# A change to a kernel

A Trainium2 kernel in Tile. Each change is traced through the code before it is run; then its result is given, and at the end why.

## The inputs

From the reference program:

~~~python
D_MODEL = 1024
BATCH = 1
SEQ = 1024
DEPTH = 2
GRID_W = 64
CTX_LEN = 256
HEAD_DIM = 64
RWKV_HEADS = 6
GQA_Q_HEADS = 6
GQA_KV_HEADS = 2
GQA_REP = GQA_Q_HEADS // GQA_KV_HEADS
NA_HEADS = 4
RWKV_W = RWKV_HEADS * HEAD_DIM
GQA_W = GQA_Q_HEADS * HEAD_DIM
GQA_KV_W = GQA_KV_HEADS * HEAD_DIM
NA_W = NA_HEADS * HEAD_DIM
D_MIX = RWKV_W + GQA_W + NA_W
DECAY_RANK = 32
ICLR_RANK = 32
RWKV_CONV_W = 3 * RWKV_W + 2 * DECAY_RANK + 2 * ICLR_RANK
RWKV_SPLIT = (RWKV_W, 2 * RWKV_W, 3 * RWKV_W, 3 * RWKV_W + 2 * DECAY_RANK)
_SPLIT_SIZES = (RWKV_CONV_W, RWKV_W, GQA_W, GQA_KV_W, GQA_KV_W, GQA_W, NA_W, NA_W, NA_W, NA_W)
D_IN = sum(_SPLIT_SIZES)
SPLIT_POINTS = tuple(int(s) for s in np.cumsum(_SPLIT_SIZES)[:-1])
Q_BLOCK = 128
NA_WIN_ROWS = 8
NA_WIN_COLS = 16
ROPE_THETA = 10000.0
DEEPNORM_ALPHA = (2 * DEPTH) ** 0.25
DEEPNORM_BETA = (8 * DEPTH) ** -0.25
LN_EPS = 1e-5
RMS_EPS = 1e-6
GN_EPS = 64e-5
kernel_name = 'hymba_style_rwkv7_gqa_natten_dit'
def setup_inputs(seed: int = 0) -> dict:
    key = jax.random.key(seed)
    ks = jax.random.split(key, 24)
    def n(k, shape):
        return jax.random.normal(k, shape, jnp.float32)
    inv_d = D_MODEL ** -0.5
    return {
        'x': n(ks[0], (BATCH, SEQ, D_MODEL)),
        'c': n(ks[1], (BATCH, D_MODEL)),
        'ctx': n(ks[2], (BATCH, CTX_LEN, D_MODEL)),
        'c_ctx': n(ks[3], (D_MODEL,)),
        'w_mod': n(ks[4], (DEPTH, D_MODEL, 3 * D_MODEL)) * (0.5 * inv_d),
        'b_mod': 0.01 * n(ks[5], (DEPTH, 3 * D_MODEL)),
        'w_in': n(ks[6], (DEPTH, D_MODEL, D_IN)) * inv_d,
        'w_out': n(ks[7], (DEPTH, D_MIX, D_MODEL)) * (DEEPNORM_BETA * D_MIX ** -0.5),
        'rwkv_conv': jnp.array([0.25, 0.5, 0.25], jnp.float32)[None, :, None]
                     + 0.05 * n(ks[8], (DEPTH, 3, RWKV_CONV_W)),
        'decay_w0': n(ks[9], (DEPTH, 2, RWKV_W)),
        'decay_w2': 0.1 * n(ks[10], (DEPTH, 2, DECAY_RANK, RWKV_W)),
        'iclr_a0': 0.5 * n(ks[11], (DEPTH, 2, RWKV_W)),
        'iclr_a2': 0.1 * n(ks[12], (DEPTH, 2, ICLR_RANK, RWKV_W)),
        'rwkv_k_k': 0.85 + 0.05 * n(ks[13], (DEPTH, RWKV_W)),
        'rwkv_k_a': 1.0 + 0.05 * n(ks[14], (DEPTH, RWKV_W)),
        'rwkv_r_k': 0.1 * n(ks[15], (DEPTH, RWKV_HEADS, HEAD_DIM)),
        'rwkv_gn_g': 1.0 + 0.05 * n(ks[16], (DEPTH, RWKV_W)),
        'rwkv_gn_b': 0.01 * n(ks[17], (DEPTH, RWKV_W)),
        'gqa_q_norm': 1.0 + 0.05 * n(ks[18], (DEPTH, HEAD_DIM)),
        'gqa_k_norm': 1.0 + 0.05 * n(ks[19], (DEPTH, HEAD_DIM)),
        'na_rpb': 0.1 * n(ks[20], (DEPTH, NA_HEADS, 2 * NA_WIN_ROWS - 1, 2 * NA_WIN_COLS - 1)),
        'ln_g': 1.0 + 0.05 * n(ks[21], (DEPTH, D_MODEL)),
        'ln_b': 0.01 * n(ks[22], (DEPTH, D_MODEL)),
    }
def setup_inputs(seed=0):
    import zlib
    import numpy as np
    out = dict(_drawn_inputs(seed))
    spreads = {}
    factors = {'ctx': 8.0,
     'c_ctx': 5.728,
     'b_mod': 8.0,
     'decay_w2': 8.0,
     'iclr_a0': 3.971,
     'iclr_a2': 4.967,
     'rwkv_k_k': 29.394,
     'rwkv_k_a': 8.0,
     'rwkv_r_k': 2.894,
     'rwkv_gn_g': 8.0,
     'rwkv_gn_b': 64.0,
     'gqa_q_norm': 8.0,
     'gqa_k_norm': 8.0,
     'na_rpb': 64.0,
     'ln_b': 3.888}
    for name, (base, spread) in spreads.items():
        noise = np.random.default_rng([zlib.crc32(name.encode()), seed]).standard_normal(out[name].shape)
        drawn = base * np.exp(spread * noise) if base else spread * noise
        out[name] = __import__('jax').numpy.asarray(drawn.astype(out[name].dtype))
    for name, factor in factors.items():
        out[name] = (out[name] * factor).astype(out[name].dtype)
    return out
~~~

## The kernel

This version passes the check below. Parts that the changes do not touch are left out, as marked.

~~~python
from contextlib import ExitStack
import numpy as np
import concourse.bass as bass
import concourse.tile as tile
from concourse import mybir
F32 = mybir.dt.float32
F32R = mybir.dt.float32r
AF = mybir.ActivationFunctionType
ALU = mybir.AluOpType
AX = mybir.AxisListType
PSUM = bass.MemoryType.PSUM
DRAM = bass.MemoryType.DRAM
D = 1024
T = 1280
# ... lines 15 to 34 left out
def body(tc, a):
    nc = tc.nc
    st = ExitStack()
    const = st.enter_context(tc.tile_pool(name="const", bufs=1))
# ... lines 39 to 152 left out
        with tc.high_priority(offset=200):
            return sw, wp, load()
    def layer_proj(l, hd, fw, lay, mid):
# ... lines 156 to 161 left out
        lay.update(lowrank(l, const, s2.enter_context(tc.tile_pool(name=f"aw{l}", bufs=1, reuse_waits="tile"))))
# ... lines 163 to 390 left out
    def h_first(hd):
        sw, wp, load = first_weights(0, later=True)
        with ExitStack() as es:
            wq = es.enter_context(tc.tile_pool(name="wm", bufs=3, reuse_waits="tile"))
            xp = es.enter_context(tc.tile_pool(name="xs", bufs=3, reuse_waits="tile"))
            es.enter_context(tc.tile_pool(name="pn", bufs=4, space=PSUM))
# ... lines 397 to 430 left out
    def lowrank(l, pool, apool):
        zw = [pool.tile([98, 384], F32R, tag=f"zw{d}", name=f"zw{d}") for d in range(2)]
        aw = [apool.tile([96, 384], F32R, tag=f"aw{d}", name=f"aw{d}") for d in range(2)]
        with tc.tile_pool(name=f"lr{l}", bufs=2) as lp:
# ... lines 435 to 447 left out
        return dict(zw=zw, aw=aw)
# ... lines 449 to 452 left out
    NW = T // 128
# ... lines 454 to 457 left out
    def rwkv(l, lay):
# ... lines 459 to 488 left out
        mark = {}
        def behind(ins, eng):
            if eng in mark:
                follow(ins, mark[eng])
        def wave_pre(w):
            dc = r2.tile([128, 2, 4, 3], F32, tag="dc", name="dc", bufs=4)
            prep[w] = dict(dc=dc, d=[], g=[])
            for d in range(2):
                t0 = 128 * wave_block(w, d)
                need_r = not (last and t0 < TC)
                ld = {}
                for nm, ix in (("r", 0), ("kk", 1), ("kd", 2 + d), ("bd", 4 + d)):
                    if nm == "r" and not need_r:
                        continue
                    t = r3.tile([128, 3, 128], F32, tag="ld" + nm, name="ld" + nm, bufs=2 if nm == "r" else 1)
                    nc.sync.dma_start(out=t, in_=rw_d[ix, :, :, t0:t0 + 128].rearrange("c p t -> p c t"))
                    ld[nm] = t
                ps = pa.tile([128, 384], F32, tag="pp", name="psz")
                zs = r2.tile([98, 128], F32R, tag="zs", name="zs")
                nc.gpsimd.dma_start(out=zs, in_=zs_d[d, :, t0:t0 + 128])
                nc.tensor.matmul(out=ps, lhsT=zs, rhs=zw[d], start=True, stop=True)
                th = r3.tile([128, 384], F32, tag="th", name="th")
                nc.scalar.activation(out=th, in_=ps, func=AF.Tanh, scale=0.5)
                nc.vector.tensor_scalar(out=th, in0=th, scalar1=1.0, scalar2=None, op0=ALU.add)
                cu = pa.tile([128, 3, 4, 32], F32, tag="pp", name="pcu")
                for c in range(3):
                    nc.tensor.matmul(out=cu[:, c], lhsT=th[:, 128 * c:128 * c + 128], rhs=tri[:, d], start=True, stop=True)
                lp = r2.tile([128, 3, 4, 33], F32, tag="lp", name="lp")
                iv = r3.tile([128, 3, 4, 32], F32, tag="iv", name="iv")
                o = 1 - d
                nc.gpsimd.memset(lp[:, :, :, 32 * d:32 * d + 1], 1.0)
                nc.scalar.activation(out=lp[:, :, :, o:o + 32], in_=cu, func=AF.Exp, scale=-0.5 * EM05)
                nc.scalar.activation(out=iv, in_=cu, func=AF.Exp, scale=0.5 * EM05)
                nc.scalar.copy(dc[:, d], lp[:, :, :, 32 * o:32 * o + 1].rearrange("p c j o -> p (j o) c"))
                kb = r2.tile([128, 3, 4, 64], F32, tag="kb", name="kb", bufs=2)
                v4 = lambda t: t.rearrange("p c (j t) -> p c j t", t=32)
                nc.vector.tensor_tensor(out=kb[:, :, :, 32 * d:32 * d + 32], in0=v4(ld["kd"]), in1=iv, op=ALU.mult)
                nc.gpsimd.tensor_tensor(out=kb[:, :, :, 32 - 32 * d:64 - 32 * d], in0=v4(ld["bd"]), in1=iv, op=ALU.mult)
                g = G[(2 * w + d) % 6]
                for p in range(2):
                    rs_ = slice(64 * p, 64 * p + 64)
                    gv = g[rs_, :, :, p, :].rearrange("q j c f -> q c j f")
                    nc.gpsimd.memset(g[64 - 64 * p:128 - 64 * p, :, :, p, 0:64 if need_r else 32], 0.0)
                    nc.gpsimd.tensor_tensor(out=gv[:, :, :, 0:32], in0=v4(ld["kk"])[rs_], in1=lp[rs_, :, :, d:d + 32], op=ALU.mult)
                    if need_r:
                        nc.gpsimd.tensor_tensor(out=gv[:, :, :, 32:64], in0=v4(ld["r"])[rs_], in1=lp[rs_, :, :, o:o + 32], op=ALU.mult)
                prep[w]["g"].append(g)
                prep[w]["d"].append((kb, 64 if need_r else 32))
        def wave_low(w):
            for d in range(2):
                for p in range(2):
                    q = QSA[d][p]
                    nc.sync.dma_start(out=ls_d[w % 2, q:q + 32], in_=prep[w]["g"][d][q:q + 32, :, :, p, 0:32])
            for d in range(2):
                for p in range(2):
                    q = QSA[d][p]
                    for b in range(2):
                        ln = 64 * d + 24 * (1 - p) + 12 * b
                        nc.sync.dma_start(out=lin[ln:ln + 12], in_=ls_d[w % 2, q + 16 * b:q + 16 * b + 16, :, :, 16 * b:16 * b + 16].rearrange("i j c t -> (j c) i t"))
        def wave_gram(w):
            for d in range(2):
                g, kb = prep[w]["g"][d], prep[w]["d"][d][0]
                nr = prep[w]["d"][d][1]
                for h in range(2):
                    gt = pa.tile([128, 3, 2, 64], F32, tag="pp", name="gt")
                    for c in range(3):
                        for i in range(2):
                            nc.tensor.matmul(out=gt[64 * i:64 * i + 64, c, :, :nr], lhsT=kb[:, c, 2 * h + i, :], rhs=g[:, 2 * h + i, c, :, :nr],
                                             start=True, stop=True, tile_position=(0, 64 * i))
                    for i in range(2):
                        rs_ = slice(64 * i, 64 * i + 64)
                        for p in range(2):
                            nc.vector.tensor_tensor(out=g[64 - 64 * p:128 - 64 * p, 2 * h + i, :, p, :nr], in0=gt[rs_, :, p, :nr],
                                                    in1=msk[rs_, d, :nr].unsqueeze(1).to_broadcast([64, 3, nr]), op=ALU.mult)
        def wave_kt(w):
            prep[w]["s"] = S[2 * w % 4:2 * w % 4 + 2]
            for d in range(2):
                g, kb = prep[w]["s"][d], prep[w]["d"][d][0]
                for h in range(2):
                    kt = pa.tile([128, 3, 128], F32, tag="pp", name="kt")
                    for c in range(3):
                        nc.tensor.transpose(kt[:, c, :], kb[:, c, 2 * h:2 * h + 2, :].rearrange("q j f -> q (j f)"), ident)
                    for p in range(2):
                        os_ = slice(64 - 64 * p, 128 - 64 * p)
                        for j in range(2):
                            nc.scalar.copy(g[os_, 2 * h + j, :, p, :], kt[64 * j:64 * j + 64, :, 64 * p:64 * p + 64])
        def wave_inv(w):
            nn = r2.tile([128, 16, 16], F32, tag="nn", name="nn")
            behind(nc.vector.tensor_copy(nn[0:64], lin[0:64].rearrange("p i t -> p t i")), "v")
            behind(nc.vector.tensor_copy(nn[64:128], lin[64:128]), "v")
            e = r2.tile([128, 16, 16], F32, tag="e", name="e")
            nc.gpsimd.memset(e, 0.0)
            nc.gpsimd.memset(e.rearrange("p i t -> p (i t)")[:, 0:256:17], 1.0)
            tmp_ = r2.tile([128, 64], F32, tag="tmp", name="tmp")
            for j in range(15):
                n = 15 - j
                tmp = tmp_[:, 0:n * (j + 1)].rearrange("p (n k) -> p n k", k=j + 1)
                nc.vector.tensor_tensor(out=tmp, in0=nn[:, j + 1:, j:j + 1].to_broadcast([128, n, j + 1]),
                                        in1=e[:, j:j + 1, :j + 1].to_broadcast([128, n, j + 1]), op=ALU.mult)
                nc.vector.tensor_tensor(out=e[:, j + 1:, :j + 1], in0=e[:, j + 1:, :j + 1], in1=tmp, op=ALU.subtract)
            ee = r2.tile([128, 16, 2, 16], F32, tag="nn", name="ee")
            for d in range(2):
                ls_ = slice(64 * d, 64 * d + 64)
                nc.vector.tensor_copy(ee[ls_, :, 1 - d, :], e[ls_].rearrange("p i t -> p t i"))
                nc.scalar.copy(ee[ls_, :, d, :], e[ls_])
            for d in range(2):
                for p in range(2):
                    q = QSA[d][p]
                    for b in range(2):
                        ln = 64 * d + 24 * (1 - p) + 12 * b
                        nc.sync.dma_start(
                            out=inv_d[w % 2, q + 16 * b:q + 16 * b + 16, :, :, 16 * b:16 * b + 16].rearrange("i x c t -> c (i x) t"),
                            in_=ee[ln:ln + 12].rearrange("p i x t -> p (i x) t"))
            di = r2.tile([128, 2, 4, 3, 32], F32, tag="di", name="di")
            nc.sync.dma_start(out=di.rearrange("p x j c t -> p x (j c) t"), in_=inv_d[w % 2])
            prep[w]["di"] = di
        def wave_merge(w):
            gs, di = prep[w]["g"], prep[w]["di"]
            po = di[:, 0]
            tt = r2.tile([128, 4, 3, 32], F32, tag="tt", name="tt", bufs=2)
            for x_, lhs in enumerate((None, po)):
                mg = pa.tile([128, 4, 3, 32], F32, tag="pp", name="mg")
                for j in range(4):
                    for c in range(3):
                        for d in range(2):
                            for p in range(2):
                                q = QSA[d][p]
                                nc.tensor.matmul(out=mg[q:q + 32, j, c, :], lhsT=(gs[d][q:q + 32, j, c, p, 0:32] if lhs is None else lhs[q:q + 32, j, c, :]),
                                                 rhs=di[q:q + 32, x_, j, c, :], start=True, stop=True, tile_position=(q, q))
                if lhs is None:
                    nc.vector.tensor_tensor(out=po, in0=mg, in1=omk.unsqueeze(1).unsqueeze(1).to_broadcast([128, 4, 3, 32]), op=ALU.mult)
# ... lines 620 to 626 stand in the diff
            if not (last and w < 2):
                yst = r2.tile([128, 4, 3, 64], F32, tag="yst", name="yst")
            for j in range(4):
                s = 4 * w + j
                x, xn = X[s % NX], X[(s + 1) % NX]
                jc = (j, 3 - j)
                for d in range(2):
                    t0 = 128 * wave_block(w, d) + 32 * jc[d]
                    for p in range(2):
                        q, qs = QV[d][p], QSA[d][p]
                        nc.sync.dma_start(out=x[q:q + 32, d, :, p, :],
                                          in_=vt_d[t0:t0 + 32, :].rearrange("t (c e v) -> t c e v", c=3, e=2)[:, :, p, :])
                        ms = nc.gpsimd.memset(x[qs:qs + 32, d, :, p, :], 0.0)
                for c in range(3):
                    for d in range(2):
                        for p in range(2):
                            q = QSA[d][p]
                            nc.tensor.matmul(out=rs[q:q + 32, c, :], lhsT=gs[d][:, jc[d], c, p, 0:32], rhs=x[:, d, c, p, :],
                                             start=True, stop=True, tile_position=(0, q))
                rsb = r2.tile([128, 3, 64], F32, tag="rsb", name="rsb")
                nc.scalar.copy(rsb, rs)
                for f in pend:
                    f()
                pend.clear()
                for c in range(3):
                    for d in range(2):
                        for p in range(2):
                            q = QSA[d][p]
                            nc.tensor.matmul(out=sa[q:q + 32, c, :], lhsT=tt[q:q + 32, jc[d], c, :], rhs=rsb[q:q + 32, c, :],
                                             start=True, stop=True, tile_position=(q, q))
                for d in range(2):
                    for p in range(2):
                        q = QSA[d][p]
                        eng = nc.scalar.copy if (d, p) != (1, 1) else nc.vector.tensor_copy
                        eng(x[q:q + 32, d, :, p, :], sa[q:q + 32])
                for d in range(2):
                    for c in range(3):
                        for p in range(2):
                            nc.tensor.matmul(out=z[64 * p:64 * p + 64, d, c, :], lhsT=ss[d][:, jc[d], c, p, :], rhs=x[:, d, c, p, :],
                                             start=True, stop=True, tile_position=(0, 64 * p))
                if s < 4 * NW - 1:
# ... lines 668 to 677 stand in the diff
        def out_step(w, j, x, jc, gs, yst):
            y = pa.tile([128, 3, 64], F32, tag="pp", name="py")
            for c in range(3):
                for d in range(2):
                    for p in range(2):
                        q = QSA[d][p]
                        nc.tensor.matmul(out=y[q:q + 32, c, :], lhsT=gs[d][:, jc[d], c, p, 32:64], rhs=x[:, d, c, p, :],
                                         start=True, stop=True, tile_position=(0, q))
            nc.scalar.copy(yst[:, j], y)
            if j == 3:
                for d in range(2):
                    for p in range(2):
                        q = QSA[d][p]
                        nc.sync.dma_start(out=y_d[d, 128 * w:128 * w + 128, :][:, 192 * p:192 * p + 192].rearrange("(j t) f -> t j f", t=32),
                                          in_=yst[q:q + 32].rearrange("t j c v -> t j (c v)"))
        def dcj(v, j):
            return bass.AP(tensor=v.tensor, offset=v.offset, ap=[v.ap[0], [21 - 6 * j, 2], [1, 3], [0, 64]])
        hv = lambda t: t.rearrange("p h v -> p (h v)")
        def out_load(b, odd):
            t4 = ("th", "iv") if odd else ("ldkd", "ldbd")
            if odd:
                y, yb = r3.tile([128, 6, 64], F32, tag="ldkk", name="yo", bufs=1), r2.tile([128, 6, 64], F32, tag="lp", name="yo")
            else:
                y, yb = (r3.tile([128, 6, 64], F32, tag="ldr", name="yo", bufs=2) for _ in range(2))
            bv, gt = (r3.tile([128, 3, 128], F32, tag=t, name="go", bufs=1) for t in t4)
            ts_ = slice(128 * b, 128 * b + 128)
            nc.sync.dma_start(out=hv(y), in_=y_d[0, ts_, :])
            for j in range(4):
                st_ = (7 if b < 2 else 47) - 4 * b - j
                nc.sync.dma_start(out=hv(yb)[32 * j:32 * j + 32], in_=y_d[1, 32 * st_:32 * st_ + 32, :])
            nc.sync.dma_start(out=bv, in_=rw_d[6, :, :, ts_].rearrange("c p t -> p c t"))
            nc.sync.dma_start(out=gt, in_=gate_d[0:3, :, ts_].rearrange("c p t -> p c t"))
            return ts_, y, yb, bv, gt
        def out_block(ts_, y, yb, bv, gt):
            behind(nc.gpsimd.tensor_tensor(out=y, in0=y, in1=yb, op=ALU.add), "g")
            sm = r3.tile([128, 2, 6], F32, tag="sm", name="sm")
            behind(nc.vector.tensor_reduce(out=sm[:, 0], in_=y, op=ALU.add, axis=AX.X), "v")
            nc.vector.tensor_scalar(out=sm[:, 0], in0=sm[:, 0], scalar1=-1.0 / 64, scalar2=None, op0=ALU.mult)
            nc.vector.tensor_tensor(out=y, in0=y, in1=sm[:, 0].unsqueeze(2).to_broadcast([128, 6, 64]), op=ALU.add)
            nc.scalar.activation(out=yb, in_=y, func=AF.Square)
            nc.vector.tensor_reduce(out=sm[:, 1], in_=yb, op=ALU.add, axis=AX.X)
            nc.vector.tensor_scalar(out=sm[:, 1], in0=sm[:, 1], scalar1=1.0 / 64, scalar2=GN_EPS, op0=ALU.mult, op1=ALU.add)
            nc.gpsimd.tensor_tensor(out=sm[:, 1], in0=sm[:, 1], in1=nhalf[:, 0:1].to_broadcast([128, 6]), op=ALU.pow)
            nc.vector.tensor_tensor(out=yb.rearrange("p (c e) v -> p e c v", e=2), in0=y.rearrange("p (e c) v -> p e c v", e=2),
                                    in1=sm[:, 1].rearrange("p (e c) -> p e c", e=2).unsqueeze(3).to_broadcast([128, 2, 3, 64]), op=ALU.mult)
            ps = pa.tile([128, 3, 128], F32, tag="pp", name="pso")
            for c in range(3):
                nc.tensor.transpose(ps[:, c], hv(yb)[:, 128 * c:128 * c + 128], ident)
            for c in range(3):
                nc.scalar.activation(out=y.rearrange("p (c e) v -> p c (e v)", e=2)[:, c], in_=ps[:, c], func=AF.Identity,
                                     scale=pp[:, l, PC_GG + c:PC_GG + c + 1], bias=pp[:, l, PC_GB + c:PC_GB + c + 1])
            ybc = y.rearrange("p (c e) v -> p c (e v)", e=2)
# ... lines 730 to 747 stand in the diff
                    loaded.append(out_load(waiting.pop(0), i))
        for f in pend:
            f()
        for f in loaded:
            out_block(*f)
        es.close()
    def attention(l):
        last = l == DEPTH - 1
        lo = TC if last else 0
        es = ExitStack()
        kw = dict(side="right", reuse_waits="tile")
        ap1 = es.enter_context(tc.tile_pool(name=f"at{l}", bufs=1, **kw))
        ap2 = es.enter_context(tc.tile_pool(name=f"au{l}", bufs=2, **kw))
        pst = es.enter_context(tc.tile_pool(name=f"pst{l}", bufs=2, space=PSUM, side="right"))
        py = es.enter_context(tc.tile_pool(name=f"py{l}", bufs=1, space=PSUM, side="right"))
        wn = es.enter_context(tc.tile_pool(name=f"wn{l}", bufs=1, **kw))
        ms = mod_spread(((1, 2),) if last else ((0, 2), (1, 1), (1, 0)), wn, pst)
        onec = ap1.tile([128, 32], F32, tag="onec", name="onec")
        nc.vector.memset(onec, 1.0)
        nl = [0]
        k2s = [ap1.tile([65, T], F32R, tag=f"k2{i}", name=f"k2{i}") for i in range(2)]
        for z in k2s:
            nc.vector.tensor_scalar(out=z[64:65, :], in0=ident[64:65, 0:64].unsqueeze(2).to_broadcast([1, 64, 20]), scalar1=0.0, scalar2=1.0, op0=ALU.mult, op1=ALU.add)
        nk = [0]
        def dup(src, c0=0):
            nl[0] += 1
            sg_ = ap2.tile([128, T], F32, tag="k1", name="stg") if nl[0] == 2 else ap2.tile([128, T], F32, tag="stg", name="stg", bufs=1)
            eng = nc.scalar if nl[0] <= 2 else nc.sync
            for i in range(2):
                eng.dma_start(out=sg_[64 * i:64 * i + 64, c0:], in_=src[:, c0:])
            return sg_
        def load_k(h):
            sg_ = dup(k_d[h])
            k1 = ap2.tile([128, T], F32R, tag="k1", name="k1")
            k2 = k2s[nk[0] % 2]
            nk[0] += 1
            nc.scalar.copy(k1, sg_)
            nc.gpsimd.tensor_tensor(out=k2[0:64, :], in0=sg_[0:64, :], in1=k1[0:64, :], op=ALU.subtract)
            return k1, k2
        def load_q(h):
            sg_ = dup(q_d[h], lo)
            q1 = ap2.tile([128, T], F32R, tag="q1", name="q1")
            q2 = ap2.tile([65, T], F32R, tag="q2", name="q2")
            nc.scalar.copy(q1[:, lo:], sg_[:, lo:])
            nc.scalar.copy(q2[0:64, lo:], q1[0:64, lo:])
            nc.gpsimd.tensor_tensor(out=q1[64:128, lo:], in0=sg_[64:128, lo:], in1=q1[64:128, lo:], op=ALU.subtract)
            return q1, q2
        def load_v(src, col):
            v = ap2.tile([128, 10, 64], F32, tag="v", name="v")
            nc.sync.dma_start(out=v, in_=src[:, :, col:col + 64].rearrange("j p c -> p j c"))
            return v
        def pair_max(q, k, jobs, nq, bias):
            nm = ap2.tile([128, 8], F32, tag="nm", name="nm")
            for i, job in enumerate(jobs):
                q0 = job["q0"]
                for qt in range(nq // 128):
                    qc = q0 + 128 * qt
                    pcs = job["parts"](qt)
                    mx = ap2.tile([128, 4], F32, tag="mx", name="mx", bufs=4)
                    for n_, (c0, o, bcol) in enumerate(pcs):
                        sp_ = pst.tile([128, 512], F32, tag="sm", name="sm", bufs=2)
                        nc.tensor.matmul(out=sp_[:, :o], lhsT=q[0][:, qc:qc + 128], rhs=k[0][:, c0:c0 + o], start=True, stop=True)
                        if bcol is None:
                            nc.vector.tensor_reduce(out=mx[:, n_:n_ + 1], in_=sp_[:, :o], op=ALU.max, axis=AX.X)
                        else:
                            nc.vector.tensor_tensor_reduce(out=sp_[:, :o], in0=sp_[:, :o], in1=bias[0][:, bcol:bcol + o], scale=1.0, scalar=-3.0e38,
                                                           op0=ALU.add, op1=ALU.max, accum_out=mx[:, n_:n_ + 1])
                        if n_ == len(pcs) - 1:
                            nc.vector.tensor_reduce(out=nm[:, 4 * i + qt:4 * i + qt + 1], in_=mx[:, :len(pcs)], op=ALU.max, axis=AX.X, negate=True)
                        yield
            for i, job in enumerate(jobs):
                q0 = job["q0"]
                mt = pst.tile([128, 512], F32, tag="sm", name="mt", bufs=2)
                for qt in range(nq // 128):
                    nc.tensor.matmul(out=mt[64:65, 128 * qt:128 * qt + 128], lhsT=nm[:, 4 * i + qt:4 * i + qt + 1], rhs=ident, start=True, stop=True, tile_position=(0, 64))
                nc.scalar.copy(q[1][64:65, q0:q0 + nq], mt[64:65, :nq])
                yield
        def pair_main(q, k, v, jobs, nq, och, bias, end):
            gt = ap2.tile([128, 512], F32, tag="gt", name="gtl")
            ct, cr = divmod(och, 128)
# ... lines 828 to 839 left out
            def weigh(stop=False):
                lanes = [[], []]
                for x_ in range(max(len(u[3]) for u in todo)):
                    for i, first, pt, tiles in todo:
                        t, cc, _ = tiles[x_]
# ... lines 845 to 860 left out
                todo.clear()
                after.clear()
# ... lines 863 to 949 left out
        def job(q0, steps, parts):
            return dict(q0=q0, steps=steps, parts=parts)
# ... lines 952 to 991 left out
        while True:
# ... lines 993 to 999 left out
            if cur is not None:
# ... lines 1001 to 1004 left out
                for i, _ in enumerate(pair_main(*cur, nxt is None)):
# ... lines 1006 to 1009 left out
                    if n_it >= 20 and n_it % 3 == 0:
                        next(ms, None)
# ... lines 1012 to 1014 left out
            if mg is not None:
                for _ in mg:
# ... lines 1017 to 1022 left out
        for _ in ms:
# ... lines 1024 to 1037 left out
    def out_proj(l, so, ow, x_src, x_dst, hd):
# ... lines 1039 to 1191 left out
        for _ in nm:
# ... lines 1193 to 1197 left out
    with tc.tile_pool(name="zt", bufs=1) as ztp:
# ... lines 1199 to 1250 left out
    same = (i // 32) == (j // 32)
# ... lines 1252 to 1256 left out
    of, ob = (ii >= 16) & (t < 16), (ii < 16) & (t >= 16)
# ... lines 1258 to 1288 left out
~~~

## The check

Each version is built for the chip and then run in the instruction-level simulator with its race detector on. The run must end, and the outputs must be finite and agree with the reference within bounds. A version can fail by a data race, a semaphore race, a deadlock, NaN or inf, wrong values, a read of memory that it has not written, or a refusal by the build. The simulator fills memory that was never written with NaN and refuses most reads of bytes that still belong to an earlier tile. Tile gives a tile its slot at its first write; tiles of one tag take their slots in the order in which the code first writes them, while other ready work may be reordered; a deadlock over slots is found when the kernel is built. The race detector takes semaphore waits and drains, with what follows from them, as order. Queue order serves between TensorE's matmuls and transposes, except in the row-tile case below; on another engine it does not order a compute instruction's write after an earlier compute instruction's read, whatever the distance. It also counts as data races, when nothing orders them, two engines on one PSUM bank and 32-partition quadrant, reads included; two matmuls from different row tiles of one tiling mode into one bank and quadrant; and two Pool instructions in which different Q7 cores both read or both write the same 16 partitions, the cores being counted from each operand's start partition. A wait on an engine's compute instruction covers its earlier compute instructions. Most reads of SBUF or PSUM bytes last written under another tensor's name are refused, padding included.

## Change 1, to the kernel above

~~~diff
--- before.py
+++ after.py
@@ -620,7 +620,7 @@
                 else:
                     nc.vector.tensor_tensor(out=tt, in0=mg, in1=di[:, 1], op=ALU.subtract)
             prep[w]["tt"] = tt
-        def wave_chain(w):
+        def wave_chain(w, between):
             pr = prep.pop(w)
             gs, ss, dc, tt = pr["g"], pr["s"], pr["dc"], pr["tt"]
             yst = None
@@ -668,10 +668,12 @@
                     for p in range(2):
                         o = slice(64 * p, 64 * p + 64)
                         up = nc.vector.tensor_tensor(out=xn[o, :, :, p, :], in0=z[o], in1=dcj(dc[o, 0, j], j), op=ALU.mult)
-                    if j == 1:
-                        mark.update(v=up, g=ms)
+                    mark.update(v=up, g=ms)
                 if yst is not None:
                     pend.append(lambda j=j, x=x, jc=jc: out_step(w, j, x, jc, gs, yst))
+                for f, v in between[j]:
+                    if v < NW:
+                        f(v)
             for f in pend:
                 f()
             pend.clear()
@@ -730,18 +732,22 @@
             nc.gpsimd.tensor_tensor(out=ybc, in0=ybc, in1=bv, op=ALU.add)
             nc.vector.tensor_tensor(out=ybc, in0=ybc, in1=gt, op=ALU.mult)
             nc.sync.dma_start(out=yg_d[0:3, :, ts_].rearrange("c p t -> p c t"), in_=ybc)
-        stages = dict(p=wave_pre, g=wave_gram, l=wave_low, i=wave_inv, k=wave_kt, m=wave_merge)
         waiting, loaded = [], []
-        for w in range(-3, NW):
-            if w >= 0:
-                wave_chain(w)
+        def out_blocks(_):
             for f in loaded:
                 out_block(*f)
-            loaded = []
-            for c in "ikpglm":
-                v = w + (2 if c in "ikm" else 3)
-                if 0 <= v < NW:
-                    stages[c](v)
+            loaded.clear()
+        for w in range(2):
+            wave_pre(w)
+            wave_gram(w)
+            wave_low(w)
+            if w == 0:
+                wave_inv(w)
+                wave_kt(w)
+        wave_merge(0)
+        for w in range(NW):
+            n1, n2 = w + 1, w + 2
+            wave_chain(w, (((out_blocks, 0), (wave_inv, n1), (wave_kt, n1)), ((wave_pre, n2),), ((wave_gram, n2), (wave_low, n2)), ((wave_merge, n1),)))
             waiting += (11 - w, w) if w > 5 else (0, 1) if w == 1 and not last else ()
             for i in range(2 if w > 5 else 1):
                 if waiting:
~~~

### Trace

**Step 1. Hunks in order.**
- H1: `wave_chain(w, between)` gains a tuple of per-step work. No buffer is touched.
- H2: `mark.update(v=up, g=ms)` loses its `if j == 1`. After each step j, `for f, v in between[j]` emits stage functions when `v < NW`. This places users of G, S, `lin`, `ls_d`, `inv_d`, PSUM tag `pp` and tags `kb`, `dc`, `di`, `tt`, `nn`, `e`, `ld*`, `lp`, `th`, `iv` inside the chain.
- H3: the `stages` dict and the loop from -3 go. A prologue, `out_blocks`, and a loop from 0 replace them. Look-ahead falls from three waves to two.

**Step 2. Stage sequence by hand.** NW = 1280/128 = 10.
Old order: p0 g0 l0 | i0 k0 p1 g1 l1 m0 | i1 k1 p2 g2 l2 m1 | chain0, i2 k2 p3 g3 l3 m2, and so on.
New order: p0 g0 l0 i0 k0, p1 g1 l1, m0. Then chain0 carries [j0: i1 k1] [j1: p2] [j2: g2 l2] [j3: m1].
Middle trip w=5: i6 k6, p7, g7 l7, m6.
w=8: n1=9 and n2=10, so i9 k9 and m9 run, and pre, gram and low are skipped. w=9: both are skipped, and only `out_blocks` with v=0 runs.
Every wave 0..9 gets each stage once, in the order p, g, l, i, k, m.

**Step 3. Are the keys of `prep` present?** `pr = prep.pop(w)` needs g, s, dc and tt. For w=0, `prep[0]["s"]` comes from kt0 and `prep[0]["tt"]` from m0, both in the prologue. For w=1, kt1 ran at j=0 and m1 at j=3 of chain0. The pop of w removes only w, and the stages inside touch w+1 and w+2. No key is missing.

**Step 4. G ring.** `G[(2 * w + d) % 6]` holds three waves. During chain(w), waves w, w+1 and w+2 are live. At w=1, pre(3) takes indices 0 and 1. Those belonged to wave 0, whose last readers are the `rs` matmuls and `out_step(0, 3)`, flushed by `for f in pend` at the end of chain0. Wave 1 uses 2,3 and wave 2 uses 4,5. Does pre(w+2) at j=1 hit a deferred `out_step(w, 1)`? That step reads `gs[d]` of wave w, a different index. The ring is just large enough.

**Step 5. S ring.** `S[2*w % 4 : +2]` holds two waves. kt(w+1) runs at j=0 of chain(w) and writes the pair of w-1. Its readers, the `z` matmuls of chain(w-1), all precede it in code. In chain(0), kt1 writes S[2:4] while chain0 reads S[0:2]. The pairs are disjoint.

**Step 6. `kb`, two slots, two tiles per wave.** Readers are gram and kt. In the prologue kt0 precedes p1. In chain(w), kt(w+1) at j=0 precedes pre(w+2) at j=1. Had pre come first, the third `kb` would wait on a reader written later. The tuple order rules that out.

**Step 7. Other tags.**
- `dc`, 4 slots: waves w, w+1, w+2 need three.
- `tt`, 2 slots: tt(w) is read at each step of chain(w), and merge(w+1) comes after the j=3 readers in code. Two tiles fit.
- `di`: the default count is in left-out lines, so one slot is assumed as worst case. di(w+1) is written at j=0 and read by merge at j=3. The next is written in chain(w+1). In the prologue, di0 is read by m0 before i1.
- `nn`/`ee`, `e`, `tmp`: all used within one `wave_inv`.
- `yst`: first written in the deferred `out_step(w, 0)`, after the wave w-1 DMA. Its sequence is unchanged.

**Step 8. `lin`, `ls_d`, `inv_d`.** low(w) fills `lin` and inv(w) reads it. Sequence: l0 i0 l1 i1 l2 i2. No fill overtakes an unread one: l2 is at j=2 of chain0 and i1 at j=0. The DRAM buffers alternate by w % 2 with the same alternation as before, and each inverse block is read back in the same `wave_inv`. The initial zero of `inv_d` is in left-out lines and no hunk moves it.

**Step 9. `out_load` and `out_block` share tags with pre.** `out_load` takes `ldr` twice, `ldkd`, `ldbd`, `ldkk`, `lp`, `th`, `iv`. If pre came between the load and its block, a one-slot tag would wait on a later reader. At w=6, `waiting` gets 5 and 6, and two loads are written after chain(6), after pre(8). In chain(7), `out_blocks` runs at j=0 and pre(9) at j=1. The load is consumed first. At w=1 in the non-last layer, block 0 is loaded after chain1 and consumed at j=0 of chain2, before pre(4). After w=9 the final `for f in loaded` takes the rest. `loaded.clear()` empties the same list that the loop appends to, so no block is repeated or lost.

**Step 10. `y_d` readiness.** `out_load` still follows chain(w), whose closing flush emits the `y_d` DMAs. The block list is untouched. The DMA-to-DMA order is a tracked dependency on `y_d`, and the Trainium skill asks for a completion wait there, which Tile's access tracking supplies.

**Step 11. `mark` and `behind`.** Can an edge point forward? `up` and `ms` are set in step j before `between[j]` runs, so every marked instruction precedes its follower. Vector follows vector and Pool follows Pool. `follow` itself is left out. At s=39, `mark` is not updated and keeps s=38, still earlier. No cycle arises.

**Step 12. PSUM.** `rs`, `sa` and `z` are not allocated in `wave_chain`, so they outlive it, and the moved stages write none of them. They use `pp`: `gt`, `kt`, `mg`, `psz`, `pcu`, `pso`. Each is read out right after its fill, before the next needed one. The Trainium skill says live tiles never share a bank under Tile. Row tiles: `mg[q:q+32]` has position `(q, q)`, and `sa[q:q+32]` the same, so one quadrant sees one row tile. `rs` and `py` use `(0, q)` with 128 rows. Interleaving adds no second row tile to a bank and quadrant.

**Step 13. Pool neighbours.** Pre's memsets and products now sit between the `x` memsets of steps j=1 and j=2. The skill warns that consecutive Pool instructions are no barrier between Q7 cores. Do any overlap in bytes, or do different Q7 cores both write the same 16 partitions? `x` and `g`, `lp`, `kb` are different tensors, so they share no bytes; but their start partitions can differ, so different Q7 cores can write the same 16 partitions, and such pairs rest on Tile's waits. Within `g`, the memset covers the half at 64-64p of plane p and the product the half at 64p, disjoint. On reuse by w+3 the start partitions match. `ldkk` is read from partition 64 by pre and from 0 by an odd `out_block`, but a DMA write into the slot stands between, with waits on both sides.

**Step 14. Deferred lambda.** `pend` binds j, x and jc as defaults, and w, gs and yst belong to that call. `between` work runs before the flush but changes none of them. X slots are advanced by s as before.

**Step 15. Weighing.** No fault was found. The riskiest new access is pre(w+2) at j=1, writing `kb` and the G pair of wave w-1 during a live chain. It is closed by `(wave_kt, n1)` at j=0 and by `% 6`. Left-out allocation lines and `follow` leave some doubt. The forecast is that this version passes.

Verdict before the run: it passes the check (chance of passing: 85 in 100).

### Result

The version passed the check. It also gave the right result on a Trainium2 chip.

## Why change 1 passed

A near version deadlocked:

~~~text
DeadlockException: Deadlock detected!
Tile lp_4833 (needed by I-4835, InstMemset from kernel.py::519) is waiting for a slot of tag 'lp' (without tag= or offset=, a tile's tag is its name) of pool 'rx0' (bufs=1); all of that tag's slots are held by lp_4799.
Tile ldkd_4784 (needed by I-4785, InstDMACopy from kernel.py::504) is waiting for a slot of tag 'ldkd' (without tag= or offset=, a tile's tag is its name) of pool 'ry0' (bufs=1); all of that tag's slots are held by go_4567.
[cut]
~~~

From that version to this one:

~~~diff
--- before.py
+++ after.py
@@ -734,4 +734,8 @@
             nc.sync.dma_start(out=yg_d[0:3, :, ts_].rearrange("c p t -> p c t"), in_=ybc)
         waiting, loaded = [], []
+        def out_blocks(_):
+            for f in loaded:
+                out_block(*f)
+            loaded.clear()
         for w in range(2):
             wave_pre(w)
@@ -744,8 +748,5 @@
         for w in range(NW):
             n1, n2 = w + 1, w + 2
-            wave_chain(w, (((wave_inv, n1), (wave_kt, n1)), ((wave_pre, n2),), ((wave_gram, n2), (wave_low, n2)), ((wave_merge, n1),)))
-            for f in loaded:
-                out_block(*f)
-            loaded = []
+            wave_chain(w, (((out_blocks, 0), (wave_inv, n1), (wave_kt, n1)), ((wave_pre, n2),), ((wave_gram, n2), (wave_low, n2)), ((wave_merge, n1),)))
             waiting += (11 - w, w) if w > 5 else (0, 1) if w == 1 and not last else ()
             for i in range(2 if w > 5 else 1):
~~~

The place most likely to break was the tag sharing between `out_load` and `wave_pre`. An even `out_load` puts `go` tiles in `ldkd` and `ldbd`, each `bufs=1`. `out_block` reads them, and until then the slots are held.

In this version `(out_blocks, 0)` comes first in `between[0]` and `(wave_pre, n2)` stands in `between[1]`, so that reader is written before the next `ldkd` tile.

The near version ran `for f in loaded` only after `wave_chain`, which already contained `wave_pre`. Its message shows the result: `ldkd_4784` waits for a slot held by `go_4567`. The load is likely block 0, made after `wave_chain(1)`, and the waiting tile that of `wave_pre(4)` inside `wave_chain(2)`. The wait of `lp_4833` on `lp_4799` is likely a consequence, since both are likely the two `lp` tiles of one `wave_pre`; the cut message does not give the link.

The deciding rule, that tiles of one tag get their slots in written order, comes from the check's description; the message shows it applied. Before the change, each loop trip ran `out_block` before the `p` stage, which gave the same protection. The near version yields no program, so nothing of it reaches a chip; this version gave the right result there.

The trace in hindsight. Step 9 decided it: it names the shared tags and places `out_blocks` at j=0 ahead of `wave_pre` at j=1, for block 0 and for w=6. Its counts hold on recount: `(11 - w, w)` gives 5 and 6, and pre(8) is written in chain(6).

Step 7 guessed one slot for `di`; the message shows `bufs=1` for pool `rx0`, likely the same pool. Step 8 left the initial zero of `inv_d`, and step 11 `follow`, to lines left out. The pass shows that neither failed here, in the simulator or on the chip run.

To carry over. When stages are moved inside a loop body and share one-slot tags with tiles loaded in an earlier trip, check that the last reader of each loaded tile is written before the stage that allocates that tag again.
